# A change to a kernel

A Trainium2 kernel in raw Bass. Each change is traced through the code before it is run; then its result is given, and at the end why.

## The inputs

From the reference program:

~~~python
D_MODEL = 1024
BATCH = 1
SEQ = 256
DEPTH = 2
GRID_W = 64
Q_BLOCK = 128
HEAD_DIM = 64
ROPE_THETA = 10000.0
EPS = 1e-6
NEG_INF = -1e30
A_HEADS = 8
A_KV_HEADS = 2
B_HEADS = 8
B_BRANCHES = ((128, 1), (512, 4), (2048, 16))
NUM_BUCKETS = 32
REL_MAX_DISTANCE = 1024
C_HEADS = 16
C_Q_RANK = 256
C_KV_RANK = 128
C_NOPE_DIM = 64
C_ROPE_DIM = 32
C_V_DIM = 64
D_FF = 4 * D_MODEL
A_Q_W = A_HEADS * HEAD_DIM
A_KV_W = A_KV_HEADS * HEAD_DIM
B_W = B_HEADS * HEAD_DIM
AB_IN_W = A_Q_W + 2 * A_KV_W + 3 * B_W
AB_OUT_IN = A_Q_W + B_W
C_DOWN_W = C_Q_RANK + C_KV_RANK + C_ROPE_DIM
C_QK_DIM = C_NOPE_DIM + C_ROPE_DIM
C_OUT_IN = C_HEADS * C_V_DIM
N_EVEN = (DEPTH + 1) // 2
N_ODD = DEPTH // 2
N_MIXERS = 4
RMS_EPS = 1e-6
D_FF_2 = ((8 * D_MODEL // 3 + 255) // 256) * 256
DA_HEAD_DIM = 64
DA_HEADS = D_MODEL // (2 * DA_HEAD_DIM)
DA_QBLOCK = 128
RT_HEADS = 4
RT_KEY_DIM = D_MODEL // RT_HEADS
RT_VAL_DIM = 2 * RT_KEY_DIM
RT_CHUNK = 128
SG_WIDTH = 3 * D_MODEL
SG_GROUPS = 8
def setup_inputs(seed=0):
    out = dict(first_inputs(seed))
    for name, value in second_inputs(seed + 1).items():
        if name != "x":
            out[name + "_2"] = value
    return out
def setup_inputs(seed=0):
    import zlib
    import numpy as np
    out = dict(_drawn_inputs(seed))
    spreads = {}
    factors = {'norm_mix_g': 4.603,
     'a_q_norm_g': 8.0,
     'a_k_norm_g': 8.0,
     'c_q_norm_g': 8.0,
     'c_kv_norm_g': 4.633,
     'ffn1_norm_2': 3.913,
     'ffn2_norm_2': 5.488,
     'da_q_gain_2': 7.313,
     'da_k_gain_2': 7.709,
     'da_subln_2': 10.739,
     'rt_subln_2': 58.045}
    for name, (base, spread) in spreads.items():
        noise = np.random.default_rng([zlib.crc32(name.encode()), seed]).standard_normal(out[name].shape)
        drawn = base * np.exp(spread * noise) if base else spread * noise
        out[name] = __import__('jax').numpy.asarray(drawn.astype(out[name].dtype))
    for name, factor in factors.items():
        out[name] = (out[name] * factor).astype(out[name].dtype)
    return out
~~~

## The kernel

This version passes the check below. Parts that the changes do not touch are left out, as marked.

~~~python
from contextlib import ExitStack
import math
import numpy as np
import concourse.bass as bass
from concourse import mybir
F32 = mybir.dt.float32
F32R = mybir.dt.float32r
BF16 = mybir.dt.bfloat16
ALU = mybir.AluOpType
ACT = mybir.ActivationFunctionType
AX_X = mybir.AxisListType.X
P = 128
T = 256
TB = T // P
D = 1024
KC = D // P
SLAB = 2048
IN_W = SLAB // KC
OUT_K = SLAB // D
RAW = 6
SPLIT = 3
EPS = 1e-6
WARM = 9
FINAL_Q = 4
HD = 64
A_HEADS, B_HEADS, C_HEADS, DA_HEADS, RT_HEADS = 8, 8, 16, 8, 4
C_NOPE, C_ROPE, C_RANK = 64, 32, 256
C_QK = C_NOPE + C_ROPE
# ... lines 29 to 44 left out
FIRST = {}
# ... lines 46 to 80 left out
C_ID, C_ONES, C_BLK, C_ROTA, C_ROTC, C_FLIP = (k * P for k in range(6))
C_HOT = 6 * P
C_CNT = C_HOT + REL
# ... lines 84 to 89 stand in the diff
    return static if i is None else i * step + static
def program(nc, weights, x, gains, columns, consts, rel_bias, lam, rope_gain, scratch, out):
    with ExitStack() as ctx:
        def sb(name, shape, dt=F32):
            return ctx.enter_context(nc.sbuf_tensor(name, shape, dt))
# ... lines 95 to 97 left out
        whi = sb("whi", [P, SPLIT, SLAB], F32R)
        wlo = sb("wlo", [P, SPLIT, SLAB], F32R)
        h = sb("h", [P, TB, D])
        xn = sb("xn", [P, TB * D])
        xhl = sb("xhl", [P, KC, 2, T], F32R)
        xh, xl = xhl[:, :, 0, :], xhl[:, :, 1, :]
        hid = sb("hid", [P, 3, 2 * T])
        hidh = sb("hidh", [P, 3, 2, T], F32R)
# ... lines 106 to 112 stand in the diff
        first_cols, ident = first_in[:, 0:KC], first_in[:, KC:KC + P]
        zero = sb("zero", [P, 512], BF16)
# ... lines 115 to 122 left out
        rstd8 = sb("rstd8", [P, 2, 8])
# ... lines 124 to 128 left out
        rstd = sb("rstd", [P, TB])
        mx = sb("mx", [P, 4, TB])
        nmx = sb("nmx", [P, 4, TB])
        den = sb("den", [P, 4, TB])
# ... lines 133 to 139 stand in the diff
        up = [ups[:, k, :] for k in range(4)]
        accs = ctx.enter_context(nc.psum_tensor("accs", [P, 4, 512], F32))
# ... lines 142 to 144 left out
        slab_used = sem("slab_used")
# ... lines 146 to 148 left out
        tabs_loaded = sem("tabs_loaded")
# ... lines 150 to 164 left out
        def S(name):
            if name not in SEMS:
                SEMS[name] = sem(name)
            return SEMS[name]
        def W(part, n, k, lo, hi, width=IN_W):
            return part[:, n % SPLIT, k * width + lo:k * width + hi]
        def first_high(act, part):
            half = slice(part * SLAB // 2, (part + 1) * SLAB // 2)
# ... lines 173 to 176 left out
            nc.scalar.copy(whi[:, 0, half], raw[:, 0, half]).then_inc(S("first_half") if part == 0 else hi_ready, 1)
        def first_low(dve, part):
            half = slice(part * SLAB // 2, (part + 1) * SLAB // 2)
# ... lines 180 to 185 left out
        def split_high(act, m, i=None):
            act.wait_ge(raw_loaded[m % RAW], after(16 * (m // RAW + 1), i, 16))
            if m >= SPLIT:
                act.wait_ge(slab_used, after(m - SPLIT + 1, i, RAW))
            nc.scalar.copy(whi[:, m % SPLIT, :], raw[:, m % RAW, :]).then_inc(hi_ready, 1)
        def split_low(dve, m, i=None):
            dve.wait_ge(hi_ready, after(m + 1, i, RAW))
            nc.vector.tensor_tensor(wlo[:, m % SPLIT, :], raw[:, m % RAW, :],
                                    whi[:, m % SPLIT, :].bitcast(F32),
                                    ALU.subtract).then_inc(lo_ready, 1)
        def three(out_ap, sh, sl, mh, ml, first, last):
            nc.tensor.matmul(out_ap, sh, mh, start=first, stop=False)
            nc.tensor.matmul(out_ap, sh, ml, start=False, stop=False)
            return nc.tensor.matmul(out_ap, sl, mh, start=False, stop=last)
        def project_features(n, bank, blocks=(0, 1)):
# ... lines 201 to 216 left out
        def project_wide(n, banks, blocks=(0, 1)):
            for j in blocks:
                bank = banks[j]
# ... lines 220 to 227 left out
        def project_tokens(n, bank, lo=0, hi=IN_W, blocks=range(TB)):
# ... lines 229 to 235 left out
        def project_out(n, fh, fl, first=False, last=False, blocks=range(TB), halves=range(2),
                        rows=range(OUT_K)):
# ... lines 238 to 270 left out
        def first_tokens(pe, n, q, bank):
            def part(t, first, low):
                for k in range(first, first + 4):
                    dst = bank[:, t * T:(t + 1) * T]
# ... lines 275 to 436 left out
        def bring_table(function):
            slot = int(function == ACT.Exp)
            nc.scalar.activation(table_sb[:, slot:slot + 1], eps[:, :], function)
# ... lines 440 to 592 left out
        def spread(dst, column):
            heads = column.shape[1]
# ... lines 595 to 601 left out
        sub_o = sb("sub_o", [P, 2 * T])[:, :]
# ... lines 603 to 651 left out
        def feed_tensor(pe, name, kind, s, i, per):
# ... lines 653 to 661 left out
            else:
                pe.wait_ge(S("feed_hidden_low"), after(FED[name] + g + 1, i, per))
                project_out(n, lambda k: hidh[:, g % per, k, :], lambda k: hidl[:, g % per, k, :],
                            first=g == 0 and i is None).then_inc(slab_used, 1)
# ... lines 666 to 744 left out
        def area(chunk, n):
            return big[:, chunk * T:(chunk + n) * T].rearrange("p (c n) -> p c n", n=T)
        qa, ka, qb, kb_ = area(0, 4), area(4, 1), area(5, 4), area(9, 4)
        va = big[:, 13 * T:14 * T].rearrange("p (t n) -> p t n", t=TB)
        vb = big[:, 14 * T:18 * T].rearrange("p (t n) -> p t n", t=TB)
# ... lines 750 to 758 stand in the diff
        HEADS = A_HEADS + B_HEADS
        AB_PAIRS = HEADS // 2
        A_PAIRS = A_HEADS // 2
        rope_rows = tabs[:, T:2 * T]
# ... lines 763 to 782 left out
        def head_bank(u):
            return up[u % 2]
# ... lines 785 to 791 left out
        def ab_tensor(pe):
# ... lines 793 to 848 left out
            def turn(u):
# ... lines 850 to 925 left out
        def ab_scalar(act):
# ... lines 927 to 934 left out
            def root(i):
                act.wait_ge(S("ab_sums"), i + 1)
                act.wait_ge(S("scale_ready"), SCALES.index("ab_eps") + 1)
                g = GROUPS[KINDS[i]]
                for t in range(TB):
                    ins = nc.scalar.activation(std8[:, i % 2, g * t:g * t + g], sums8[:, i % 2, g * t:g * t + g],
                                               ACT.Sqrt, bias=eps_ab[:, t:t + 1], scale=1.0 / HD)
                ins.then_inc(S("ab_std"), 1)
# ... lines 943 to 946 left out
            def v_copy(s, dst, lo):
                act.wait_ge(slab_used, n_ab + s + 1)
                act.wait_ge(rstd_ready, ROOTS[0] + 1)
                for t in range(TB):
                    ins = nc.scalar.activation(dst[:, t, :], ab_bank(s)[:, t * T + lo:(t + 1) * T], ACT.Copy,
                                               scale=rstd[:, t:t + 1])
                ins.then_inc(S("ab_v"), 1)
# ... lines 954 to 1010 left out
        def ab_vector(dve):
# ... lines 1012 to 1030 left out
            def roped(i):
# ... lines 1032 to 1035 left out
                unit, cross, dst = (by_head(tok_view(tile, kind)) for tile in (unit_tok, cross_tok, roped_tok))
# ... lines 1037 to 1040 left out
                cos, sin = (rope_tab[:, at + k, :, :].unsqueeze(2).broadcast_to([P, TB, g, HD]) for k in range(2))
# ... lines 1042 to 1049 left out
            def plain(i):
                s = (3, 4, 6, 7)[i]
                at = 2 * (i >= 2)
                dst = (qb, kb_)[i % 2][:, at:at + 2, :]
# ... lines 1054 to 1108 left out
            for c in range(1, 8):
                front(2 * c)
                front(2 * c + 1)
                if c == 1:
                    dve.wait_ge(S("rope_ready"), 7)
                    nc.vector.tensor_tensor(roped_tok, roped_tok, cross_tok, ALU.add).then_inc(S("ab_roped"), 1)
# ... lines 1115 to 1127 left out
        def table_vector(dve):
            dve.wait_ge(S("rel_table"), 1)
            nc.vector.scalar_tensor_tensor(tab_sb[:, :], up[3][:, :], 8.0, cnt_sb[:, :],
                                           ALU.mult, ALU.add).then_inc(S("rel_sum"), 1)
# ... lines 1132 to 1136 left out
        n_c = FIRST["c_in"]
        n_co = FIRST["c_out"]
        C_BASE = A_HEADS + B_HEADS
        cqh, cql, ckh, ckl = hidh[:, 0, :, :], hidl[:, 0, :, :], hidh[:, 1, 0, :], hidl[:, 1, 0, :]
# ... lines 1141 to 1148 stand in the diff
            def down_turn(dst, tok):
                for c in range(2):
                    for t in range(TB):
# ... lines 1152 to 1165 stand in the diff
                for m in range(2):
                    j = 2 * w + m
                    mm = three(bank[:, m * T:(m + 1) * T], whi[:, n % SPLIT, j * P:(j + 1) * P],
                               wlo[:, n % SPLIT, j * P:(j + 1) * P], ckh, ckl, True, True)
                return mm
            def vals(t, hf, bank):
                n = n_c + 3
# ... lines 1173 to 1194 stand in the diff
                for kb in range(TB):
                    for b in range(TB):
                        mm = nc.tensor.transpose(turn_bank[:, kb * T + b * P:kb * T + (b + 1) * P],
                                                 prob4[:, u % 4, b * T + kb * P:b * T + (kb + 1) * P], ident)
                mm.then_inc(S("att_turned"), 1)
# ... lines 1200 to 1205 stand in the diff
                        mm = nc.tensor.matmul(value_bank[half(m), 0:T], vc[:, kb, 64 * u:64 * u + 64],
                                              hid[:, m, kb * T:(kb + 1) * T], start=kb == 0, stop=kb == TB - 1)
                        if kb == TB - 1:
                            mm.then_inc(S("att_o"), 1)
            def out_piece(s, t, half_):
                return project_out(n_co + s, *features(2 * s), first=s == 0, blocks=(t,), halves=(half_,))
            first_tokens(pe, n_c, 2, accs[:, 0, :]).then_inc(slab_used, 1)
            pe.wait_ge(lo_ready, n_c + 2)
            project_tokens(n_c + 1, accs[:, 1, :], blocks=(0,))
            pe.wait_ge(S("c_down"), 1)
            down_turn(up[0], cq_tok).then_inc(S("c_turned"), 1)
# ... lines 1217 to 1283 stand in the diff
            turn(10)
            scores(6)
            turn(11)
            pe.wait_ge(lo_ready, n_co + 2)
            pe.wait_ge(S("att_o_low"), C_BASE // 2 + 4)
# ... lines 1289 to 1298 left out
            pe.wait_ge(lo_ready, n_co + 3)
            pe.wait_ge(S("att_o_low"), C_BASE // 2 + 6)
# ... lines 1301 to 1305 left out
            last_slabs(pe, n_co + 2, features(4), features(6), 3, begun=True,
                       ready=lambda: pe.wait_ge(S("att_o_low"), C_BASE // 2 + 8))
        def c_scalar(act):
            def gained(dst, src, column):
                return nc.scalar.activation(dst, src, ACT.Copy, scale=cols[:, column:column + 1])
            def root(i):
                act.wait_ge(S("c_sq"), i + 1)
                for t in range(TB):
# ... lines 1314 to 1324 stand in the diff
                    act.wait_ge(S("att_turned"), C_BASE + u - 3)
                for b in range(TB):
                    nc.scalar.activation(prob4[:, u % 4, b * T:(b + 1) * T], head_bank(u)[:, b * T:(b + 1) * T],
                                         ACT.Exp, bias=nmx[:, u % 4, b:b + 1], scale=scale_c[:, b:b + 1],
                                         accum_out=den[:, u % 4, b:b + 1]).then_inc(S("att_exp"), 1)
            def turned_copy(u):
                act.wait_ge(S("att_turned"), C_BASE + u + 1)
                act.wait_ge(S("att_o"), C_BASE + u - 1)
                nc.scalar.copy(hid[:, u % 2, :], turn_bank[:, :]).then_inc(S("att_turned_copy"), 1)
            def o_high(c):
                act.wait_ge(S("att_o"), C_BASE + 2 * c + 2)
                nc.scalar.copy(xh[:, c, :], value_bank[:, 0:T]).then_inc(S("att_o_high"), 1)
            split_high(act, n_c + 2)
            raw_root_scalar(act, 2)
            act.wait_ge(slab_used, n_c + 1)
            nc.scalar.copy(cq_tok, accs[:, 0, :]).then_inc(S("c_down"), 1)
            split_high(act, n_c + 3)
            act.wait_ge(S("c_turned"), 1)
# ... lines 1343 to 1345 left out
            act.wait_ge(slab_used, n_c + 2)
            for t in range(TB):
                ins = nc.scalar.activation(c_junk[:, t * P:(t + 1) * P], accs[:, 1, t * T:t * T + P], ACT.Square,
                                           accum_out=c_sums[:, 0, t:t + 1])
# ... lines 1350 to 1441 stand in the diff
                                        ALU.max).then_inc(S("att_max"), 1)
# ... lines 1443 to 1445 left out
            def back(u):
                dve.wait_ge(S("att_exp"), TB * (C_BASE + u + 1))
                nc.vector.reciprocal(rden[:, u % 4, :], den[:, u % 4, :]).then_inc(S("att_rden"), 1)
                dve.wait_ge(S("att_rden"), C_BASE + u + 1)
# ... lines 1450 to 1453 left out
            def o_low(c):
                dve.wait_ge(S("att_o_high"), C_BASE // 2 + c + 1)
# ... lines 1456 to 1461 left out
            split_low(dve, n_c + 2)
            dve.wait_ge(S("c_xh"), 1)
            for c in range(2):
                ins = nc.vector.scalar_tensor_tensor(cql[:, c, :], up[0][:, c * T:(c + 1) * T],
# ... lines 1466 to 1502 stand in the diff
            front(2)
            front(3)
# ... lines 1505 to 1518 stand in the diff
            o_low(2)
            back(7)
            split_low(dve, n_co)
            front(8)
            front(9)
# ... lines 1524 to 1538 stand in the diff
        PAIRS = DA_HEADS // 2
# ... lines 1540 to 1719 left out
            def v_copy(p):
                act.wait_ge(slab_used, n_d + 3 * p + 3)
                if p >= 2:
                    act.wait_ge(S("d_values"), 2 * (p - 1))
                act.wait_ge(rstd_ready, ROOTS[6] + 1)
                for t in range(TB):
                    ins = nc.scalar.activation(vd[:, p % 2, t, :], v_bank[:, t * T:(t + 1) * T], ACT.Copy,
                                               scale=rstd[:, t:t + 1])
                ins.then_inc(S("d_v"), 1)
# ... lines 1729 to 1736 left out
            def root(p, t):
                act.wait_ge(S("d_sums"), 2 * p + t + 1)
                act.wait_ge(S("scale_ready"), SCALES.index("eps") + 1)
                nc.scalar.activation(std8[:, t, :], ssum8[:, t, :], ACT.Sqrt, bias=eps_raw[:, t:t + 1],
                                     scale=1.0 / HD).then_inc(S("d_std"), 1)
# ... lines 1742 to 2216 left out
        def _(pool):
# ... lines 2218 to 2220 left out
            pool.dma_start(rope_rows[:, :], rope_gain.broadcast_to([P, 4 * HD])).then_inc(S("rope_rows"), 16)
            pool.wait_ge(x_loaded[1], 16)
            pool.dma_start(rel_sb[:, :].rearrange("p (c h) -> p c h", h=B_HEADS),
                           rel_bias.unsqueeze(1).broadcast_to([NB, COPIES, B_HEADS])).then_inc(S("rel_loaded"), 16)
            pool.dma_start(hot_sb, consts[0:NB, C_HOT:C_HOT + REL]).then_inc(S("rel_loaded"), 16)
            pool.dma_start(cnt_sb, consts[:, C_CNT:C_CNT + REL]).then_inc(S("rel_loaded"), 16)
# ... lines 2227 to 2234 left out
            pool.dma_start(lamb[:, :], lam.broadcast_to([P, 4 * HD])).then_inc(lam_loaded, 16)
            pool.wait_ge(S("rel_sum"), 1)
            spread_to = bass.AP(scratch.tensor, 0, [[REL, P], [COPIES * B_HEADS * REL, B_HEADS], [1, REL]])
            pool.dma_start(spread_to, tab_sb.unsqueeze(1).broadcast_to([P, B_HEADS, REL])).then_inc(S("rel_stored"), 16)
            unit, cross, dst = (by_head(tok_view(tile, "q1")) for tile in (unit_tok, cross_tok, roped_tok))
            cos, sin = (rope_tab[:, k, :, :].unsqueeze(2).broadcast_to([P, TB, 4, HD]) for k in range(2))
# ... lines 2241 to 2244 left out
            nc.gpsimd.tensor_tensor(dst, unit, cos, ALU.mult).then_inc(S("rope_ready"), 1)
            for lo in (0, HD // 2):
                nc.gpsimd.tensor_tensor(cross[:, :, :, lo:lo + HD // 2], unit[:, :, :, HD // 2 - lo:HD - lo],
                                        sin[:, :, :, lo:lo + HD // 2], ALU.mult).then_inc(S("rope_ready"), 1)
            pool.wait_ge(S("rope_ready"), 7)
            pool.wait_ge(S("rel_stored"), 16)
# ... lines 2251 to 2257 stand in the diff
                pool.dma_start(gain[:, :], gains[s:s + 1, :].broadcast_to([P, D])).then_inc(gain_loaded, 16)
                if q == 2:
                    c_pool(pool)
                if q == FINAL_Q:
                    pool.wait_ge(S("feed_hidden_low"), FED["mlp1"] + 1)
                    pool.dma_start(final_gain, gains[4:5, :].broadcast_to([P, D])).then_inc(S("final_gain"), 16)
# ... lines 2264 to 2275 left out
                    for t, lo, hi in PIECES:
# ... lines 2277 to 2283 stand in the diff
                        nc.gpsimd.tensor_scalar(slope_dist[:, u % 2, :], dist, 8.0 * 2.0 ** (-8.0 * (u + 1) / DA_HEADS),
                                                None, ALU.mult).then_inc(S("d_slope"), 1)
                if q == 6:
                    pool.wait_ge(S("d_slope"), DA_HEADS)
                    pool.dma_start(tabs[:, :], consts[:, C_DEC:C_ALL]).then_inc(S("decay_loaded"), 16)
        @block.scalar
        def _(act):
# ... lines 2291 to 2294 left out
            act.dma_start(tabs[:, 0:T], consts[:, C_TAB:C_TAB + T]).then_inc(S("rope_loaded"), 16)
# ... lines 2296 to 2316 left out
        def _(dve):
# ... lines 2318 to 2324 stand in the diff
            c_vector(dve)
# ... lines 2326 to 2341 left out
            for k, lo in enumerate((512, 768)):
                if k == 0:
                    dve.wait_ge(slab_used, SLABS)
                nc.vector.scalar_tensor_tensor(h[:, 1, lo:lo + 256], accs[:, 3, lo - 512:lo - 256],
                                               scale_out[:, SCALED[9] % 2, 1:2],
                                               h[:, 1, lo:lo + 256], ALU.mult, ALU.add).then_inc(h_ready, 1)
        @block.tensor
        def _(pe):
            pe.wait_ge(filled, 1)
# ... lines 2351 to 2357 stand in the diff
            run_feed_tensor(pe, "swi0", "swi", FINAL_Q, 5)
# ... lines 2359 to 2379 left out
def constants():
# ... lines 2381 to 2396 left out
    ang = np.concatenate([angles(t // 64, HD // 2), angles(t % 64, HD // 2)], axis=-1)
    angc = angles(t, C_ROPE)
    p = np.arange(P)
    turn = np.arange(HD)
# ... lines 2401 to 2408 stand in the diff
        at = C_TAB + 4 * T + b * P
        c[:, at:at + width] = np.where(gap >= 0, -gap, -1e30)
# ... lines 2411 to 2416 left out
def in_slabs(w):
    n = w.shape[1] // IN_W
    return w.reshape(KC, P, n, IN_W).transpose(2, 1, 0, 3).reshape(n, P, SLAB)
# ... lines 2420 to 2424 left out
def feed_order(ins, outs):
    order = []
    for g in range(len(outs) + 1):
        if g < len(outs):
            order += [part[g] for part in ins]
        if g >= 1:
# ... lines 2431 to 2437 stand in the diff
    wq = w[:, 0:512].reshape(D, A_HEADS, HD)[:, a_order].reshape(D, 512)
    part = list(in_slabs(np.concatenate([wq, w[:, 512:]], axis=1)))
    slabs += [part[k] for k in (2, 0, 1, 3, 5, 7, 4, 6, 8)]
    w = i["ab_w_out"][0]
    wa = w[0:512].reshape(A_HEADS, HD, D)[a_order].reshape(512, D)
    slabs += list(out_slabs(np.concatenate([wa, w[512:]], axis=0)))
    def mlp(k):
        return feed_order([in_slabs(i["mlp_w1"][k])], out_slabs(i["mlp_w2"][k]))
    def swi(win, wout):
# ... lines 2447 to 2460 stand in the diff
    slabs += mlp(1)
    slabs += swi(i["ffn1_w_in_2"][0], i["ffn1_w_out_2"][0])
# ... lines 2463 to 2486 left out
    def rows(g):
# ... lines 2488 to 2504 left out
~~~

## The check

Each version is built for the chip and then run in the instruction-level simulator with its race detector on. The run must end, and the outputs must be finite and agree with the reference within bounds. A version can fail by a data race, a semaphore race, a deadlock, NaN or inf, wrong values, a read of memory that it has not written, or a refusal by the build. The simulator fills memory that was never written with NaN and refuses most reads of bytes that still belong to an earlier tile.

## Change 1, to the kernel above

~~~diff
--- before.py
+++ after.py
@@ -84,6 +84,7 @@
 C_TAB = C_CNT + REL
 C_DEC = C_TAB + 4 * T + TB * T
 C_ALL = C_DEC + RT_HEADS * TB * T
+KR_TAB = 4 * T + T + P
 G_AQ, G_AK, G_CQ, G_CKV, G_DQ, G_DK, G_SUB, G_RT = 0, 1, 2, 4, 5, 6, 7, 8
 G_ALL = G_RT + RT_HEADS * RT_DV // P
 def after(static, i, step):
@@ -106,7 +107,6 @@
         hidl = sb("hidl", [P, 3, 2, T], F32R)
         big = sb("big", [P, 40 * T])
         gain = sb("gain", [P, D])
-        rotc = sb("rotc", [P, P])[:, :]
         tabs = sb("tabs", [P, 2048])
         cols = sb("cols", [P, G_ALL])
         first_in = sb("first_in", [P, KC + P])
@@ -133,7 +133,8 @@
         rden = sb("rden", [P, 4, TB])
         rlam = sb("rlam", [P, 2, TB])
         ls = sb("ls", [P, 8])
-        cosC, sinC = (tabs[:, k * T:(k + 1) * T] for k in (2, 3))
+        q_turns = tabs[:, 2 * T:4 * T].rearrange("p (m n) -> p m n", m=2)
+        kr_turns = tabs[:, KR_TAB:6 * T].rearrange("p (t n) -> p t n", t=TB)
         lamb = tabs[:, 6 * T:7 * T]
         decay = tabs[:, 0:RT_HEADS * TB * T].rearrange("p (h n) -> p h n", h=RT_HEADS)
         ups = ctx.enter_context(nc.psum_tensor("ups", [P, 4, 512], F32))
@@ -750,9 +751,8 @@
         toep = big[:, 18 * T:18 * T + B_HEADS * WIN].rearrange("p (h n) -> p h n", h=B_HEADS)
         def half(u):
             return slice(64 * (u % 2), 64 * (u % 2) + 64)
-        qc, kc, qr_c = area(0, 8), area(8, 8), area(16, 4)
-        kr_c, kr_cos = big[:, 20 * T:21 * T], big[:, 21 * T:22 * T]
-        q_cos = area(22, 2)
+        q_full, k_full = area(0, C_HEADS), area(C_HEADS, C_HEADS)
+        k_sides = k_full.rearrange("p (c m) n -> p c m n", m=2)
         vc = big[:, 32 * T:40 * T].rearrange("p (t n) -> p t n", t=TB)
         n_ab = FIRST["ab_in"]
         n_abo = FIRST["ab_out"]
@@ -1141,8 +1141,7 @@
         cq_tok = xn[:, 0:2 * T]
         ckv_tok = xn[:, 2 * T:4 * T].rearrange("p (t n) -> p t n", t=TB)
         c_junk = xn[:, 4 * T:5 * T]
-        kr_rows = xn[:, 6 * T:7 * T]
-        q_ropes = hid[:, 2, :]
+        kr_terms = hid[:, 2, 0:TB * 2 * C_ROPE].rearrange("p (t n) -> p t n", t=TB)
         scale_c = sb("scale_c", [P, TB])
         c_sums = sb("c_sums", [P, 2, TB])
         def c_tensor(pe):
@@ -1152,14 +1151,13 @@
                         mm = nc.tensor.transpose(dst[:, c * T + t * P:c * T + (t + 1) * P],
                                                  tok[:, t * T + c * P:t * T + (c + 1) * P], ident)
                 return mm
-            def queries(s, w, bank):
+            def queries(w, bank):
+                n = n_c + (2 if w < 4 else 4)
                 for m in range(2):
-                    j = 2 * w + m
+                    j = 2 * (w % 4) + m
                     for k in range(2):
-                        mm = three(bank[:, m * T:(m + 1) * T],
-                                   W(whi, n_c + s, k, j * P, (j + 1) * P, 768),
-                                   W(wlo, n_c + s, k, j * P, (j + 1) * P, 768),
-                                   cqh[:, k, :], cql[:, k, :], k == 0, k == 1)
+                        mm = three(bank[:, m * T:(m + 1) * T], W(whi, n, k, j * P, (j + 1) * P, D),
+                                   W(wlo, n, k, j * P, (j + 1) * P, D), cqh[:, k, :], cql[:, k, :], k == 0, k == 1)
                 return mm
             def keys(w, bank):
                 n = n_c + 3
@@ -1173,22 +1171,19 @@
                 sl = slice(1024 + hf * 512, 1536 + hf * 512)
                 return three(bank, ckh[:, t * P:(t + 1) * P], ckl[:, t * P:(t + 1) * P],
                              whi[:, n % SPLIT, sl], wlo[:, n % SPLIT, sl], True, True)
-            def query_turn(s, bank):
-                pe.wait_ge(S("c_taken"), (1, 7)[s])
-                nc.tensor.matmul(bank, rotc, q_ropes, start=True, stop=True).then_inc(S("c_qrot"), 1)
             def scores(c):
-                if c >= 1:
-                    pe.wait_ge(S("att_exp"), TB * (C_BASE + 2 * c))
-                for b in range(TB):
-                    for m in range(2):
-                        nc.tensor.matmul(head_bank(m)[:, b * T:(b + 1) * T], qc[half(m), c, b * P:(b + 1) * P],
-                                         kc[half(m), c, :], start=True, stop=False)
-                    for m in range(2):
-                        rows = slice(64 * m + 32 * (c % 2), 64 * m + 32 * (c % 2) + C_ROPE)
-                        mm = nc.tensor.matmul(head_bank(m)[:, b * T:(b + 1) * T], qr_c[rows, c // 2, b * P:(b + 1) * P],
-                                              kr_c[rows, :], start=False, stop=True)
-                        if b == 1:
-                            mm.then_inc(S("att_scores"), 1)
+                pe.wait_ge(S("c_q_taken"), c + 1)
+                pe.wait_ge(S("c_k_taken"), c // 2 + 1)
+                if c == 1:
+                    pe.wait_ge(S("c_kr_spread"), 32)
+                for m in range(2):
+                    if c >= 1:
+                        pe.wait_ge(S("att_exp"), TB * (C_BASE + 2 * c - 1 + m))
+                    for b in range(TB):
+                        mm = nc.tensor.matmul(head_bank(m)[:, b * T:(b + 1) * T],
+                                              q_full[:, 2 * c + m, b * P:(b + 1) * P], k_full[:, 2 * c + m, :],
+                                              start=True, stop=True)
+                    mm.then_inc(S("att_scores"), 1)
             def turn(u):
                 pe.wait_ge(S("att_probs"), TB * (C_BASE + u + 1))
                 pe.wait_ge(S("att_turned_copy"), C_BASE + u)
@@ -1200,6 +1195,8 @@
             def values(c):
                 pe.wait_ge(S("att_turned_copy"), C_BASE + 2 * c + 2)
                 pe.wait_ge(S("att_o_low"), C_BASE // 2 + c)
+                if c in (0, 4):
+                    pe.wait_ge(S("c_v_taken"), 2 if c == 0 else 4)
                 for kb in range(TB):
                     for m in range(2):
                         u = 2 * c + m
@@ -1217,67 +1214,65 @@
             project_tokens(n_c + 1, accs[:, 1, :], blocks=(1,)).then_inc(slab_used, 1)
             pe.wait_ge(lo_ready, n_c + 3)
             pe.wait_ge(S("c_xl"), 1)
-            queries(2, 2, accs[:, 2, :]).then_inc(S("c_q"), 1)
-            queries(2, 0, accs[:, 3, :]).then_inc(S("c_q"), 1)
+            queries(0, accs[:, 2, :]).then_inc(S("c_q"), 1)
+            queries(1, accs[:, 3, :]).then_inc(S("c_q"), 1)
+            queries(2, accs[:, 0, :]).then_inc(S("c_q"), 1)
             pe.wait_ge(S("c_down"), 2)
             down_turn(up[1], xn[:, 2 * T:4 * T]).then_inc(S("c_turned"), 1)
-            queries(2, 1, accs[:, 0, :]).then_inc(slab_used, 1)
-            pe.wait_ge(S("c_kr"), 1)
-            nc.tensor.matmul(up[3][:, 0:T], rotc, kr_rows, start=True, stop=True).then_inc(S("c_krot"), 1)
-            query_turn(0, up[2])
+            pe.wait_ge(S("c_q_taken"), 1)
+            queries(3, accs[:, 2, :]).then_inc(slab_used, 1)
             pe.wait_ge(lo_ready, n_c + 4)
             pe.wait_ge(S("c_xl"), 2)
-            keys(0, accs[:, 1, :]).then_inc(S("c_q"), 1)
-            pe.wait_ge(S("c_taken"), 1)
-            vals(0, 0, accs[:, 2, :]).then_inc(S("c_q"), 1)
-            pe.wait_ge(S("c_taken"), 2)
-            vals(1, 0, accs[:, 3, :]).then_inc(S("c_q"), 1)
-            pe.wait_ge(S("c_taken"), 3)
-            pe.wait_ge(S("c_qrope"), 1)
-            pe.wait_ge(S("c_krope"), 1)
+            keys(0, accs[:, 1, :]).then_inc(S("c_k"), 1)
+            pe.wait_ge(S("c_q_taken"), 2)
+            vals(0, 0, accs[:, 3, :]).then_inc(S("c_v"), 1)
+            pe.wait_ge(S("c_q_taken"), 3)
+            vals(1, 0, accs[:, 0, :]).then_inc(S("c_v"), 1)
+            pe.wait_ge(S("c_kr"), 2)
             scores(0)
-            pe.wait_ge(S("c_taken"), 4)
-            keys(1, accs[:, 0, :]).then_inc(S("c_q"), 1)
-            keys(2, accs[:, 1, :]).then_inc(S("c_q"), 1)
-            pe.wait_ge(S("c_v"), 1)
-            vals(0, 1, accs[:, 2, :]).then_inc(S("c_q"), 1)
+            pe.wait_ge(S("c_k_taken"), 1)
+            keys(1, accs[:, 1, :]).then_inc(S("c_k"), 1)
+            pe.wait_ge(S("c_q_taken"), 4)
+            vals(0, 1, accs[:, 2, :]).then_inc(S("c_v"), 1)
+            pe.wait_ge(S("c_v_taken"), 1)
+            keys(2, accs[:, 3, :]).then_inc(S("c_k"), 1)
             turn(0)
             scores(1)
             turn(1)
             pe.wait_ge(lo_ready, n_c + 5)
-            pe.wait_ge(S("c_v"), 2)
-            queries(4, 2, accs[:, 3, :]).then_inc(S("c_q"), 1)
+            pe.wait_ge(S("c_v_taken"), 2)
+            queries(4, accs[:, 0, :]).then_inc(S("c_q"), 1)
             values(0)
-            pe.wait_ge(S("c_taken"), 5)
-            queries(4, 0, accs[:, 0, :]).then_inc(S("c_q"), 1)
             turn(2)
             scores(2)
             turn(3)
-            pe.wait_ge(S("c_v"), 3)
-            keys(3, accs[:, 2, :]).then_inc(S("c_q"), 1)
+            queries(5, accs[:, 1, :]).then_inc(S("c_q"), 1)
             values(1)
-            query_turn(1, accs[:, 1, :])
+            pe.wait_ge(S("c_v_taken"), 3)
+            queries(6, accs[:, 2, :]).then_inc(S("c_q"), 1)
             turn(4)
             scores(3)
             turn(5)
-            vals(1, 1, accs[:, 3, :]).then_inc(slab_used, 1)
+            pe.wait_ge(S("c_q_taken"), 6)
+            keys(3, accs[:, 1, :]).then_inc(S("c_k"), 1)
+            vals(1, 1, accs[:, 0, :]).then_inc(slab_used, 1)
             values(2)
-            pe.wait_ge(S("c_taken"), 8)
-            queries(4, 1, accs[:, 0, :]).then_inc(slab_used, 1)
+            pe.wait_ge(S("c_k_taken"), 3)
+            queries(7, accs[:, 3, :]).then_inc(slab_used, 1)
             turn(6)
-            pe.wait_ge(S("c_qrope"), 2)
             scores(4)
             turn(7)
             pe.wait_ge(lo_ready, n_co + 1)
-            pe.wait_ge(S("c_taken"), 10)
             pe.wait_ge(S("att_o_low"), C_BASE // 2 + 2)
+            pe.wait_ge(S("c_v_taken"), 4)
             out_piece(0, 0, 0)
             values(3)
+            pe.wait_ge(S("c_k_taken"), 4)
             out_piece(0, 0, 1)
             turn(8)
             scores(5)
             turn(9)
-            pe.wait_ge(S("c_v"), 4)
+            pe.wait_ge(S("c_q_taken"), 8)
             out_piece(0, 1, 0)
             values(4)
             out_piece(0, 1, 1).then_inc(slab_used, 1)
@@ -1314,11 +1309,21 @@
                     ins = nc.scalar.activation(std8[:, i, t:t + 1], c_sums[:, i, t:t + 1], ACT.Sqrt,
                                                bias=eps_ab[:, t:t + 1], scale=1.0 / (C_RANK if i else P))
                 ins.then_inc(S("c_std"), 1)
-            def ropes(bank):
-                nc.scalar.copy(q_ropes, bank).then_inc(S("c_taken"), 1)
-            def heads(dst, first, bank):
-                nc.scalar.copy(dst[:, first:first + 2, :], bank.rearrange("p (c n) -> p c n", c=2)
-                               ).then_inc(S("c_taken"), 1)
+            def take_keys(w, bank):
+                if w < 3:
+                    act.wait_ge(S("c_k"), w + 1)
+                else:
+                    act.wait_ge(S("c_k"), 4)
+                for m in range(2):
+                    ins = nc.scalar.copy(k_sides[half(m), 2 * w:2 * w + 2, m, :],
+                                         bank[half(m), :].rearrange("p (c n) -> p c n", c=2))
+                ins.then_inc(S("c_k_taken"), 1)
+            def take_values(t, hf, bank):
+                if t == 1 and hf == 1:
+                    act.wait_ge(slab_used, n_c + 4)
+                else:
+                    act.wait_ge(S("c_v"), 2 * hf + t + 1)
+                nc.scalar.copy(vc[:, t, hf * 512:hf * 512 + 512], bank).then_inc(S("c_v_taken"), 1)
             def exps(u):
                 act.wait_ge(S("att_neg_max"), C_BASE + u + 1)
                 if u >= 4:
@@ -1350,92 +1355,71 @@
             ins.then_inc(S("c_sq"), 1)
             act.wait_ge(S("scale_ready"), SCALES.index("c_eps") + 1)
             root(0)
-            act.wait_ge(S("c_q"), 1)
-            ropes(accs[:, 2, :])
             act.wait_ge(S("c_down"), 1)
             for t in range(TB):
-                ins = nc.scalar.activation(xn[:, (5 + 2 * t) * T:(6 + 2 * t) * T], cq_tok[:, t * T:(t + 1) * T], ACT.Square,
-                                           accum_out=c_sums[:, 1, t:t + 1])
+                ins = nc.scalar.activation(xn[:, (5 + 2 * t) * T:(6 + 2 * t) * T], cq_tok[:, t * T:(t + 1) * T],
+                                           ACT.Square, accum_out=c_sums[:, 1, t:t + 1])
             ins.then_inc(S("c_sq"), 1)
+            root(1)
+            bring_table(ACT.Exp)
             act.wait_ge(S("c_turned"), 2)
-            nc.scalar.copy(kr_rows, up[1][:, T:2 * T]).then_inc(S("c_kr"), 1)
             gained(ckh, up[1][:, 0:T], G_CKV).then_inc(S("c_xh"), 1)
-            root(1)
-            act.wait_ge(S("c_q"), 2)
-            heads(qc, 0, accs[:, 3, :])
-            bring_table(ACT.Exp)
-            act.wait_ge(S("c_q"), 3)
-            heads(kc, 0, accs[:, 1, :])
-            act.wait_ge(slab_used, n_c + 3)
-            heads(qc, 2, accs[:, 0, :])
-            split_high(act, n_c + 4)
+            nc.scalar.copy(k_sides[half(1), 0, 0, :], up[1][half(1), T:2 * T]).then_inc(S("c_kr"), 1)
+            nc.scalar.copy(k_sides[half(0), 0, 1, :], up[1][half(0), T:2 * T]).then_inc(S("c_kr"), 1)
+            take_keys(0, accs[:, 1, :])
+            take_values(0, 0, accs[:, 3, :])
+            take_values(1, 0, accs[:, 0, :])
             exps(0)
             exps(1)
-            act.wait_ge(S("c_q"), 6)
-            heads(kc, 2, accs[:, 0, :])
+            split_high(act, n_c + 4)
             turned_copy(0)
+            take_keys(1, accs[:, 1, :])
             turned_copy(1)
             exps(2)
             exps(3)
-            act.wait_ge(S("c_q"), 7)
-            heads(kc, 4, accs[:, 1, :])
+            take_values(0, 1, accs[:, 2, :])
             o_high(0)
-            act.wait_ge(S("c_q"), 9)
-            act.wait_ge(S("c_qrope"), 1)
-            ropes(accs[:, 3, :])
             turned_copy(2)
+            take_keys(2, accs[:, 3, :])
             turned_copy(3)
             exps(4)
             exps(5)
             o_high(1)
             turned_copy(4)
-            act.wait_ge(S("c_q"), 10)
-            heads(qc, 4, accs[:, 0, :])
             split_high(act, n_co)
             turned_copy(5)
             exps(6)
             exps(7)
+            take_keys(3, accs[:, 1, :])
+            take_values(1, 1, accs[:, 0, :])
             o_high(2)
             turned_copy(6)
-            act.wait_ge(S("c_q"), 11)
-            heads(kc, 6, accs[:, 2, :])
-            act.wait_ge(slab_used, n_c + 5)
-            heads(qc, 6, accs[:, 0, :])
+            split_high(act, n_co + 1)
             for c in range(4, 8):
                 turned_copy(2 * c - 1)
                 exps(2 * c)
                 exps(2 * c + 1)
                 o_high(c - 1)
                 turned_copy(2 * c)
-                if c < 7:
-                    split_high(act, n_co + c - 3)
+                if c in (4, 6):
+                    split_high(act, n_co + c // 2)
             turned_copy(15)
             o_high(7)
             split_high(act, n_co + 4)
         def c_pool(pool):
-            pool.wait_ge(tabs_loaded, 32)
-            wide_cos = cosC.unsqueeze(1).broadcast_to([P, 2, T])
-            wide_q = q_ropes.rearrange("p (c n) -> p c n", c=2)
-            pool.wait_ge(S("c_taken"), 1)
-            nc.gpsimd.tensor_tensor(q_cos, wide_q, wide_cos, ALU.mult).then_inc(S("c_cos"), 1)
-            pool.wait_ge(S("c_kr"), 1)
-            nc.gpsimd.tensor_tensor(kr_cos, kr_rows, cosC, ALU.mult).then_inc(S("c_cos"), 1)
-            pool.wait_ge(S("c_taken"), 7)
-            nc.gpsimd.tensor_tensor(q_cos, wide_q, wide_cos, ALU.mult).then_inc(S("c_cos"), 1)
+            for m in range(2):
+                pool.wait_ge(S("c_kr"), m + 1)
+                pool.dma_start(k_sides[half(1 - m), 1:8, m, :],
+                               k_sides[half(1 - m), 0:1, m, :].broadcast_to([64, 7, T])
+                               ).then_inc(S("c_kr_spread"), 16)
         def c_vector(dve):
-            def query_rope(s, bank):
-                dve.wait_ge(S("c_qrot"), s + 1)
-                dve.wait_ge(S("c_qrope") if s else S("c_krope"), 1)
-                turned_q = bank.rearrange("p (c n) -> p c n", c=2)
-                cross = sub_o.rearrange("p (c n) -> p c n", c=2)
-                nc.vector.tensor_tensor(cross, turned_q, sinC.unsqueeze(1).broadcast_to([P, 2, T]), ALU.mult
-                                        ).then_inc(S("c_qmul"), 1)
-                dve.wait_ge(S("c_qmul"), s + 1)
-                dve.wait_ge(S("c_cos"), 1 + 2 * s)
-                nc.vector.tensor_tensor(qr_c[:, 2 * s:2 * s + 2, :], q_cos, cross, ALU.add
-                                        ).then_inc(S("c_qrope"), 1)
-            def v_copy(t, hf, bank):
-                nc.vector.tensor_copy(vc[:, t, hf * 512:hf * 512 + 512], bank).then_inc(S("c_v"), 1)
+            def take_queries(w, bank):
+                if w in (3, 7):
+                    dve.wait_ge(slab_used, n_c + (3 if w == 3 else 5))
+                else:
+                    dve.wait_ge(S("c_q"), w + 1 - (w > 3))
+                nc.vector.tensor_tensor(q_full[:, 2 * w:2 * w + 2, :], bank.rearrange("p (c n) -> p c n", c=2),
+                                        q_turns, ALU.mult).then_inc(S("c_q_taken"), 1)
             def front(u):
                 dve.wait_ge(S("att_scores"), C_BASE + u + 1)
                 nc.vector.tensor_reduce(mx[:, u % 4, :], head_bank(u).rearrange("p (b n) -> p b n", b=TB), AX_X,
@@ -1466,37 +1450,40 @@
                                                      cols[:, G_CQ + c:G_CQ + c + 1], cqh[:, c, :].bitcast(F32),
                                                      ALU.mult, ALU.subtract)
             ins.then_inc(S("c_xl"), 1)
+            split_low(dve, n_c + 3)
+            dve.wait_ge(slab_used, n_c + 2)
+            for t in range(TB):
+                nc.vector.scalar_tensor_tensor(kr_terms[:, t, :], accs[:, 1, t * T + P:t * T + P + 2 * C_ROPE],
+                                               rstd[:, t:t + 1], kr_turns[:, t, :], ALU.mult, ALU.mult
+                                               ).then_inc(S("c_kr_terms"), 1)
+            dve.wait_ge(S("c_kr_terms"), TB)
+            for t in range(TB):
+                cos_part, sin_part = (kr_terms[:, t, k * C_ROPE:(k + 1) * C_ROPE].unsqueeze(1).broadcast_to(
+                    [P, 4, C_ROPE]) for k in range(2))
+                nc.vector.tensor_tensor(ckv_tok[:, t, P:T].rearrange("p (r n) -> p r n", r=4), cos_part, sin_part,
+                                        ALU.add)
             dve.wait_ge(S("c_std"), 1)
             nc.vector.reciprocal(rstd8[:, 0, 0:TB], std8[:, 0, 0:TB]).then_inc(S("c_rstd"), 1)
             dve.wait_ge(S("c_rstd"), 1)
             for t in range(TB):
-                nc.vector.tensor_scalar(ckv_tok[:, t, 0:P], accs[:, 1, t * T:t * T + P], rstd8[:, 0, t:t + 1], None,
-                                        ALU.mult)
-                ins = nc.vector.tensor_scalar(ckv_tok[:, t, P:T], accs[:, 1, t * T + P:(t + 1) * T],
-                                              rstd[:, t:t + 1], None, ALU.mult)
+                ins = nc.vector.tensor_scalar(ckv_tok[:, t, 0:P], accs[:, 1, t * T:t * T + P], rstd8[:, 0, t:t + 1],
+                                              None, ALU.mult)
             ins.then_inc(S("c_down"), 1)
-            split_low(dve, n_c + 3)
+            take_queries(0, accs[:, 2, :])
+            take_queries(1, accs[:, 3, :])
             dve.wait_ge(S("c_xh"), 2)
             nc.vector.scalar_tensor_tensor(ckl, up[1][:, 0:T], cols[:, G_CKV:G_CKV + 1], ckh.bitcast(F32),
                                            ALU.mult, ALU.subtract).then_inc(S("c_xl"), 1)
-            dve.wait_ge(S("c_krot"), 1)
-            nc.vector.tensor_tensor(sub_o[:, T:2 * T], up[3][:, 0:T], sinC, ALU.mult).then_inc(S("c_kmul"), 1)
-            dve.wait_ge(S("c_kmul"), 1)
-            dve.wait_ge(S("c_cos"), 2)
-            nc.vector.tensor_tensor(kr_c, kr_cos, sub_o[:, T:2 * T], ALU.add).then_inc(S("c_krope"), 1)
-            query_rope(0, up[2])
+            take_queries(2, accs[:, 0, :])
+            take_queries(3, accs[:, 2, :])
             dve.wait_ge(S("c_std"), 2)
             nc.vector.reciprocal(rstd8[:, 1, 0:TB], std8[:, 1, 0:TB]).then_inc(S("c_rstd"), 1)
             dve.wait_ge(S("c_rstd"), 2)
             nc.vector.tensor_scalar(scale_c[:, :], rstd8[:, 1, 0:TB], C_QK ** -0.5, None, ALU.mult
                                     ).then_inc(S("c_rstd"), 1)
             dve.wait_ge(S("c_rstd"), 3)
-            dve.wait_ge(S("c_q"), 4)
-            v_copy(0, 0, accs[:, 2, :])
             front(0)
             front(1)
-            dve.wait_ge(S("c_q"), 5)
-            v_copy(1, 0, accs[:, 3, :])
             back(0)
             back(1)
             split_low(dve, n_c + 4)
@@ -1505,14 +1492,14 @@
             back(2)
             o_low(0)
             back(3)
-            dve.wait_ge(S("c_q"), 8)
-            v_copy(0, 1, accs[:, 2, :])
+            take_queries(4, accs[:, 0, :])
             front(4)
             front(5)
             back(4)
             o_low(1)
             back(5)
-            query_rope(1, accs[:, 1, :])
+            take_queries(5, accs[:, 1, :])
+            take_queries(6, accs[:, 2, :])
             front(6)
             front(7)
             back(6)
@@ -1524,15 +1511,16 @@
             back(8)
             o_low(3)
             back(9)
-            dve.wait_ge(slab_used, n_c + 4)
-            v_copy(1, 1, accs[:, 3, :])
+            take_queries(7, accs[:, 3, :])
+            split_low(dve, n_co + 1)
             for c in range(5, 8):
                 front(2 * c)
                 front(2 * c + 1)
                 back(2 * c)
                 o_low(c - 1)
                 back(2 * c + 1)
-                split_low(dve, n_co + c - 4)
+                if c != 6:
+                    split_low(dve, n_co + (2 if c == 5 else 3))
             o_low(7)
         n_d = FIRST["da_in"]
         n_do = FIRST["da_out"]
@@ -2251,7 +2239,6 @@
             diagonals = bass.AP(scratch.tensor, P - 1, [[B_HEADS * REL - 1, P], [REL, B_HEADS], [1, WIN]])
             pool.dma_start(toep, diagonals).then_inc(S("rel_read"), 16)
             pool.dma_start(tabs[:, 2 * T:C_DEC - C_TAB], consts[:, C_TAB + 2 * T:C_DEC]).then_inc(tabs_loaded, 16)
-            pool.dma_start(rotc, consts[:, C_ROTC:C_ROTC + P]).then_inc(tabs_loaded, 16)
             for q in range(1, 10):
                 pool.wait_ge(xn_ready, 3 * q)
                 s = q if q < FINAL_Q else q + 1
@@ -2277,7 +2264,7 @@
                         nc.gpsimd.tensor_scalar(h[:, t, lo:hi], h_gained[:, t, lo:hi], final_rstd[:, t:t + 1], None,
                                                 ALU.mult).then_inc(h_ready, 1)
                 if q == 5:
-                    pool.wait_ge(tabs_loaded, 32)
+                    pool.wait_ge(tabs_loaded, 16)
                     for u in range(DA_HEADS):
                         if u >= 2:
                             pool.wait_ge(S("d_biased"), 4 * (u - 1))
@@ -2318,7 +2305,7 @@
             norm_vector(dve, 0, 0, FIRST["ab_in"])
             ab_vector(dve)
             dve.wait_ge(cols_loaded, 16)
-            dve.wait_ge(tabs_loaded, 32)
+            dve.wait_ge(tabs_loaded, 16)
             norm_vector(dve, 1, 1, FIRST["mlp0"], 0)
             run_feed(dve, "mlp0", "mlp", feed_vector)
             norm_vector(dve, 2, 2, FIRST["c_in"], 1)
@@ -2351,7 +2338,6 @@
             stay_warm(WARM)
             pe.wait_ge(mats_loaded, 16)
             ab_tensor(pe)
-            pe.wait_ge(tabs_loaded, 32)
             run_feed_tensor(pe, "mlp0", "mlp", 1, 2)
             c_tensor(pe)
             run_feed_tensor(pe, "mlp1", "mlp", 3, FINAL_Q)
@@ -2401,8 +2387,14 @@
     signed = np.where(turn < HD // 2, -1.0, 1.0)
     for k, table in enumerate([np.cos(ang)[:, turn % 32], np.sin(ang)[:, turn % 32] * signed]):
         c[:, C_TAB + k * P:C_TAB + (k + 1) * P] = table.reshape(TB, P, HD).transpose(1, 0, 2).reshape(P, TB * HD)
-    for k, table in enumerate([np.cos(angc)[:, p % 16], np.sin(angc)[:, p % 16]]):
-        c[:, C_TAB + (2 + k) * T:C_TAB + (3 + k) * T] = table.T
+    turn = np.arange(C_ROPE)
+    cosc = np.cos(angc)[:, turn % 16]
+    sinc = np.sin(angc)[:, turn % 16] * np.where(turn < C_ROPE // 2, -1.0, 1.0)
+    ones = np.ones((T, C_NOPE))
+    for k, table in enumerate([[ones, cosc, sinc], [cosc, sinc, ones]]):
+        c[:, C_TAB + (2 + k) * T:C_TAB + (3 + k) * T] = np.concatenate(table, axis=1).T
+    c[:, C_TAB + KR_TAB:C_TAB + 6 * T] = np.stack([cosc, sinc], axis=1).reshape(
+        TB, P, 2, C_ROPE).transpose(1, 0, 2, 3).reshape(P, TB * 2 * C_ROPE)
     for b in range(TB):
         width = (b + 1) * P
         gap = (b * P + p)[:, None] - t[None, 0:width]
@@ -2431,7 +2423,6 @@
             order.append(outs[g - 1])
     return order
 def pack(i):
-    zeros = np.zeros
     a_order = np.arange(A_HEADS).reshape(2, 4).T.reshape(-1)
     slabs = []
     w = i["ab_w_in"][0]
@@ -2447,14 +2438,14 @@
         return feed_order([in_slabs(win[:, :D_FF2]), in_slabs(win[:, D_FF2:])], out_slabs(wout))
     slabs += mlp(0)
     w = i["c_w_down"][0]
-    slabs += list(in_slabs(np.concatenate([w[:, 0:384]] + [w[:, 384:416]] * 4, axis=1)))
-    w = i["c_w_uq"][0].reshape(2, P, 2, 8, C_QK)
-    queries = []
-    for s in range(2):
-        part = np.concatenate([w[:, :, s, :, 0:C_NOPE].reshape(2, P, 512),
-                               w[:, :, s][:, :, [0, 2, 1, 3, 4, 6, 5, 7], C_NOPE:].reshape(2, P, 256)], axis=2)
-        part = part.transpose(1, 0, 2).reshape(P, 1536)
-        queries.append(np.concatenate([part, zeros((P, SLAB - 1536), np.float32)], axis=1))
+    swapped = (np.arange(C_ROPE) + C_ROPE // 2) % C_ROPE
+    kr = w[:, 384:416]
+    slabs += list(in_slabs(np.concatenate([w[:, 0:384], kr, kr[:, swapped], kr, kr[:, swapped]], axis=1)))
+    w = i["c_w_uq"][0].reshape(2, P, C_HEADS, C_QK)
+    nope, rope = w[..., 0:C_NOPE], w[..., C_NOPE:]
+    full = np.stack([np.concatenate([nope, rope, rope[..., swapped]], axis=3)[:, :, 0::2],
+                     np.concatenate([rope, rope[..., swapped], nope], axis=3)[:, :, 1::2]], axis=3)
+    queries = list(full.reshape(2, P, 2, D).transpose(2, 1, 0, 3).reshape(2, P, SLAB))
     w = i["c_w_ukv"][0].reshape(P, C_HEADS, 2 * HD)
     slabs += [queries[0], np.concatenate([w[:, :, 0:HD].reshape(P, D), w[:, :, HD:].reshape(P, D)], axis=1), queries[1]]
     slabs += list(out_slabs(i["c_w_out"][0]))
~~~

### Trace

1. The diff in order:
- `KR_TAB = 4*T+T+P` is added. `rotc` goes. `q_turns` and `kr_turns` become views of `tabs`.
- `q_full` takes chunks 0..15 of `big`, `k_full` chunks 16..31, with the `k_sides` view. `kr_terms` is in `hid[:, 2]`.
- `queries` is rewritten, and `scores` and `values` get new waits. `query_turn` goes.
- The PE order is rewritten over `accs` 0..3, with counters `c_q`, `c_k`, `c_v` and `c_*_taken`.
- ACT gains `take_keys` and `take_values`, and its splits move. `c_pool` becomes two DMAs. DVE gains `take_queries` and token-side rope.
- `tabs_loaded` drops from 32 to 16, and the PE wait on it goes. Constants and `pack` are rebuilt.

2. Tables. The mask writes start at `C_TAB+4T+b*P` with width `(b+1)*P`: b=0 covers 1024..1151 and b=1 covers 1152..1407. `KR_TAB` is 1408, and 6T is 1536, so 128 columns hold TB × 64. There is no overlap. The DMA brings 2T..6T in one 16-count, and DVE waits for 16 before the C layer. Pool and PE read no table in the C layer. Removing `rotc` removes both the second 16 and PE's only visible need for that wait.

3. Weights. `full` is (2,P,8,2,128), which puts head 2c+m in order. Reshaping to (2,P,2,1024) and transposing gives slab s, k-major. `W(..., k, j*P, (j+1)*P, D)` with j=2(w%4)+m reads head 2w+m. For w=5, m=1, j=3 in slab n_c+4 is head 11, and the destination is `q_full[:, 11]`. This is correct.

4. Algebra. Even q rows are nope, rope·cos, swapped·sin; odd rows are rope·cos, swapped·sin, nope. `q_turns` m=0 is [1,cos,sin] and m=1 is [cos,sin,1]. Keys hold roped kr twice in the matching 64 rows. The product is nope·k + (rope·cos + swapped·sin)·kr. The sign table is −1 for the first 16, with swap (i+16)%32: a half rotation.

5. Who writes all of `k_full`? `take_keys` writes `k_sides[half(m), 2w:2w+2, m]`. The copies write `[half(1),0,0]` and `[half(0),0,1]`. The DMAs write `[half(1-m), 1:8, m]`. Every row of 16 heads is written, with no intersection. `scores(0)` follows `c_kr` 2 and `scores(1)` follows `c_kr_spread` 32, the full count of both DMAs; the Trainium skill (DMA: Bandwidth & Descriptors) says only the full increment means landed, and the wait is for the total. Each DMA waits for its own source copy (`m + 1`).

6. Key rope on DVE. `slab_used, n_c+2` covers `accs[:,1]`. Two terms are counted on `c_kr_terms`, waited at TB, then added into `ckv_tok[:, t, P:T]` as 4×32. The later `c_down` increment comes from the same in-order queue. `kr_terms` reuses `hid[:,2]`, whose feed readers belong to mlp0, behind the PE wait chain. Does `rstd` have a completed write? Formerly the read followed `c_std` 1; now it precedes it. The raw root on DVE stands in left-out lines 1456-1461, so the wait that closes this cannot be seen. It stays a risk.

7. PSUM start. `queries(2)` goes to accs0 after `c_down` 1 (the cq copy). `queries(3)` goes to accs2 after taken 1. `keys(0)` goes to accs1 after `c_xl` 2, which follows `c_std` 1 (the ACT squares) and the DVE reads. `vals(0,0)` goes to accs3 after taken 2, and `vals(1,0)` to accs0 after taken 3. `scores(0)` overwrites up0/up1 after `c_kr` 2 and `c_xl` 2.

8. Do two engines read one bank together? ACT's square and DVE's `kr_terms` both follow `slab_used, n_c+2` on accs1. ACT's kr copies follow the `c_xh` increment, while DVE reads `up[1]` for `ckl`. The Trainium skill (PSUM — Partial Sum Buffer) says reads against reads on one bank × quadrant collide on silicon. The pairs are real. Whether the simulator's detector counts two reads is not shown; no value changes between two readers there, since nothing is written. This is the main doubt for B.

9. PSUM middle.
- `keys(1)` accs1 after `c_k_taken` 1; `vals(0,1)` accs2 after `c_q_taken` 4; `keys(2)` accs3 after `c_v_taken` 1.
- `queries(4)` accs0 after `c_v_taken` 2. `queries(5)` accs1 has no own wait, but `scores(2)` waited `c_k_taken` 2//2+1=2. `queries(6)` accs2 after `c_v_taken` 3.
- `keys(3)` accs1 after `c_q_taken` 6. `vals(1,1)` accs0 held queries 4, taken at 5, so it is covered. `queries(7)` accs3 after `c_k_taken` 3.
- Output pieces start after `c_v_taken` 4, `c_k_taken` 4 and `c_q_taken` 8 for both last banks.

10. Counters. `c_q` increments are w=0,1,2,4,5,6, and DVE waits `w+1-(w>3)`: 1,2,3,4,5,6. w=3 and w=7 use `slab_used` n_c+3 and n_c+5; vals(1,1) gives n_c+4, and `take_values(1,1)` waits for it. `c_v` waits are 1,2,3; `c_k` waits 1..4. Each has one producer.

11. Deadlock, first trips. DVE takes 0 and 1, then needs `c_xh` 2. ACT needs `c_turned` 2, and PE needs `c_down` 2, issued earlier on DVE. ACT then takes keys 0 and values; `vals(1,0)` needs taken 3, which DVE reaches after `c_xl` 2. Then `scores(0)`, fronts, exps and backs follow. `split_high(n_c+4)` needs `slab_used` n_c+2, already met.

12. Middle. PE `turn(5)` needs `back(5)`, after `o_low(1)`, after `o_high(1)`, fed by `values(1)` earlier on PE. `c_q_taken` 6 comes just after `back(5)`. `exps(6)` follows `split_high(n_co)`, needing `slab_used` n_c+3, met. `turn(7)` needs `o_high(2)`, which stands behind `take_keys(3)` and `take_values(1,1)`, both issued on PE before `values(2)`.

13. Last. `turn(9)` needs `back(9)`; `take_queries(7)` follows and needs n_c+5, met. `split_high(n_co+1)` needs n_c+4; +2 needs n_c+5; +3 at c=6 needs n_co+1, given by the fourth output piece. Low halves go n_co, +1, +2 (c=5), +3 (c=7), in order and no later than before. `scores(c)` exp waits are TB·(16+2c−1+m), exactly heads 2c−2+m. No cycle appears.

14. `vc` is protected: `values(0)` waits for 2 and `values(4)` for 4. ACT and DVE write only to SBUF from PSUM, Pool issues only SBUF DMAs, and SBUF use shrinks by 512 bytes.

15. Weighing: the layout, counts and bank handovers close. The riskiest new access is `k_full` read in `scores(1)`, closed by `c_kr_spread` 32. Left open are the two read-with-read bank overlaps and the unseen wait for `rstd`; neither is shown to fail. A pass is the likelier outcome.

Verdict before the run: it passes the check (chance of passing: 72 in 100).

### Result

The version failed with a data race.

~~~text
PsumBankConflict: PSUM bank conflict (core 0): Activation READ(accs) and the earlier DVE READ(accs) both use PSUM bank 5, partitions 0-31, and nothing orders them: the earlier instruction is DVE instruction #288 and engine Activation is only synchronized with DVE instructions through #279.
Prior Instruction I-2396 : DVE TensorScalarPtr out=[dt.float32@hid_set+1088:[[1536, 128], [1, 64]]] in=[dt.float32@accs_set+896:[[2048, 128], [1, 64]], dt.float32@rstd_set+1:[[2, 128], [1, 1]], dt.float32@tabs_set+1472:[[2048, 128], [1, 64]]] op0=AluOpType.mult reverse0=False op1=AluOpType.mult reverse1=False apply_transpose=False is_tensor_scalar_addr=False is_scalar_tensor_tensor=True is_tensor_tensor_scan=False negate_second_output=False  update:S[c_kr_terms]++1
Current Instruction I-615 : ACT Activation wait:S[slab_used]>=47 out=[dt.float32@xn_set+1024:[[2048, 128], [1, 128]], dt.float32@c_sums_set:[[4, 128], [1, 1]]] in=[dt.float32@accs_set+512:[[2048, 128], [1, 128]], 0, 1, 0] func=ActivationFunctionType.Square 
~~~

## Trying a fix

Step 8 found it: the earlier DVE READ, #288, is `kr_terms`; the Activation READ, ordered only through #279, is the square, both on bank 5. DVE must wait for `c_sq`. Its second pair, on `up[1]`, needs the kr copies before the `c_xh` increment.

~~~diff
--- before.py
+++ after.py
@@ -1364,7 +1364,7 @@
             bring_table(ACT.Exp)
             act.wait_ge(S("c_turned"), 2)
-            gained(ckh, up[1][:, 0:T], G_CKV).then_inc(S("c_xh"), 1)
             nc.scalar.copy(k_sides[half(1), 0, 0, :], up[1][half(1), T:2 * T]).then_inc(S("c_kr"), 1)
             nc.scalar.copy(k_sides[half(0), 0, 1, :], up[1][half(0), T:2 * T]).then_inc(S("c_kr"), 1)
+            gained(ckh, up[1][:, 0:T], G_CKV).then_inc(S("c_xh"), 1)
             take_keys(0, accs[:, 1, :])
             take_values(0, 0, accs[:, 3, :])
@@ -1453,4 +1453,5 @@
             split_low(dve, n_c + 3)
             dve.wait_ge(slab_used, n_c + 2)
+            dve.wait_ge(S("c_sq"), 1)
             for t in range(TB):
                 nc.vector.scalar_tensor_tensor(kr_terms[:, t, :], accs[:, 1, t * T + P:t * T + P + 2 * C_ROPE],
~~~

The first `c_sq` increment follows both squares, so the DVE reads of that bank now come after them, and ACT reaches the squares without needing anything later on DVE. `c_xh` 2 now stands behind all three ACT reads of `up[1]`, and no count changes. The remaining risk is a fault later in the rewritten layer, in the rebuilt weights or in a left-out line, since the first run stopped early. A pass is more likely than not. Chance of passing: 77 in 100.

The patched version passed the check.

The pass confirms that ordering ACT's reads before DVE's closes the reported bank conflict; the patched version was not run on a chip. The patch cures it and keeps the change whole. It gives up the overlap of the squares with the `kr_terms` multiplies, and the start of the `ckl` subtraction before the kr copies end. No run tested the swapped `up[1]` lines alone, so no run shows that hunk to be needed; by the printed order the kr copies and the `ckl` read are unordered without it. Another place for the second mend is DVE, with a wait for `c_kr` 2.

## Why change 1 failed

Two engines that access one PSUM bank and quadrant need an order between them, reads against reads included. Two waits for the same `slab_used` value give none, since one PE increment releases both engines.

Before the change, every C-layer DVE read of `accs[:, 1, :]` stood behind `dve.wait_ge(S("c_std"), 1)`, which follows `root(0)` and so the squares.

A chip would be harmed if the reads overlap: the Trainium skill (PSUM — Partial Sum Buffer) measured ScalarE-read with VectorE-read on one bank and quadrant raising `PSUM_COLLISION`, with mostly wrong data in the colliding readers.

The trace in hindsight. Step 8 went wrong in its weighing. It named the exact pair, then set it aside because "no value changes between two readers there, since nothing is written". The run reports two such reads as a conflict, and the skill page that step 8 cites reports wrong data returned to colliding readers.

Step 6 noted that the read "Formerly" followed `c_std` 1 but asked only about `rstd`, not about what that wait did for the bank. Step 15 then wrote of the two overlaps and the `rstd` wait that "neither is shown to fail", though step 8 had called the pairs real. The patched version orders both pairs; no run reported the second. The waits and bank handovers recounted in steps 9 and 10 hold.

To carry over. When a PSUM read is moved above a wait, list every other engine that accesses the same bank and quadrant, and require an order between the accesses, by one wait or by a chain of waits. An increment that releases two engines does not order them against each other, and reads of one bank × quadrant by two engines collide where they overlap in time.
